# A change to a kernel

A Trainium2 kernel in raw Bass. Each change is traced through the code before it is run; then its result is given, and at the end why.

## The inputs

From the reference program:

~~~python
D_MODEL = 2048
BATCH = 1
SEQ = 256
DEPTH = 1
CHUNK = 64
HEAD_DIM = 64
D_MIX = D_MODEL
A_WIDTH = D_MIX // 4
B_WIDTH = D_MIX // 4
C_WIDTH = D_MIX // 4
D_WIDTH = D_MIX - A_WIDTH - B_WIDTH - C_WIDTH
A_HEADS = A_WIDTH // HEAD_DIM
B_HEADS = B_WIDTH // HEAD_DIM
C_HEADS = C_WIDTH // (2 * HEAD_DIM)
A_DECAY_LORA = 64
A_ICLR_LORA = 64
A_GATE_LORA = 128
B_LEFT_CHUNKS = 8
B_BAND = (B_LEFT_CHUNKS + 1) * CHUNK
REL_CLIP = 128
T5_BUCKETS = 32
T5_MAX_DIST = 128
Q_BLOCK = 128
CONV_WIDTH = 3
N_GROUPS = 4
EXPERTS_PER_GROUP = 8
N_EXPERTS = N_GROUPS * EXPERTS_PER_GROUP
TOP_K_IN_GROUP = 2
EXPERT_HIDDEN = 256
RMS_EPS = 1e-6
RWKV_GN_EPS = 64e-5
SUBLN_EPS = 1e-5
NEG_INF = -1e30
A_COLS = 3 * A_WIDTH + A_DECAY_LORA + A_ICLR_LORA + A_GATE_LORA
B_COLS = 3 * B_WIDTH
C_COLS = 3 * C_WIDTH
D_COLS = 3 * D_WIDTH
IN_COLS = A_COLS + B_COLS + C_COLS + D_COLS
kernel_name = "hybrid_parallel_heads_streaming_encoder"
~~~

The reference program's inputs, by name, type and shape:

~~~text
x: float32 [1, 256, 2048]
w_in: float32 [1, 2048, 6400]
w_out: float32 [1, 2048, 2048]
norm_mix: float32 [1, 2048]
norm_ffn: float32 [1, 2048]
norm_final: float32 [2048]
rwkv_mu: float32 [1, 1792]
rwkv_w0: float32 [1, 512]
rwkv_w2: float32 [1, 64, 512]
rwkv_a0: float32 [1, 512]
rwkv_a2: float32 [1, 64, 512]
rwkv_g2: float32 [1, 128, 512]
rwkv_k_k: float32 [1, 512]
rwkv_k_a: float32 [1, 512]
rwkv_r_k: float32 [1, 8, 64]
rwkv_gn_w: float32 [1, 512]
rwkv_gn_b: float32 [1, 512]
band_rel_bias: float32 [1, 8, 257]
t5_rel_bias: float32 [32, 4]
diff_lambda_q1: float32 [1, 64]
diff_lambda_k1: float32 [1, 64]
diff_lambda_q2: float32 [1, 64]
diff_lambda_k2: float32 [1, 64]
diff_subln_w: float32 [1, 128]
conv_w: float32 [1, 3, 512]
router_group_w: float32 [1, 2048, 4]
router_group_b: float32 [1, 4]
router_expert_w: float32 [1, 2048, 32]
router_expert_b: float32 [1, 32]
expert_w_gate: float32 [1, 32, 2048, 256]
expert_w_up: float32 [1, 32, 2048, 256]
expert_w_down: float32 [1, 32, 256, 2048]
~~~

## The kernel

This version passes the check below. Parts that the changes do not touch are left out, as marked.

~~~python
from contextlib import ExitStack
import math
import numpy as np
import concourse.bass as bass
from concourse import mybir
P = 128
SEQ, DM = 256, 2048
NM = SEQ // P
KT = DM // P
CH = 64
HD = 64
AW = DM // 4
# ... lines 13 to 15 left out
U = 256
NU_IN = IN_COLS // U
NU_OUT = DM // U
NG_IN = 4 * NU_IN
NG = 4 * (NU_IN + NU_OUT)
NA = A_COLS // U
LEAD, NHI = 3, 4
NGR, NEX, EH = 4, 8, 256
NW, NW_LATER = 10, 8
CAP = 64
NPAIR = NEX // 2
ROUNDS = SEQ // CAP
REL = 128
# ... lines 29 to 34 stand in the diff
    starts = [(-255, 15), (-90, 14), (-63, 13), (-45, 12), (-31, 11), (-22, 10), (-15, 9), (-11, 8),
              (-7, 7), (-6, 6), (-5, 5), (-4, 4), (-3, 3), (-2, 2), (-1, 1), (0, 0), (1, 17), (2, 18),
              (3, 19), (4, 20), (5, 21), (6, 22), (7, 23), (8, 24), (12, 25), (16, 26), (23, 27),
              (32, 28), (46, 29), (64, 30), (91, 31)]
    t = np.zeros((T5B, SPAN), np.float32)
    for n, (r, b) in enumerate(starts):
# ... lines 41 to 43 left out
def constants():
    i, j = np.arange(P)[:, None], np.arange(P)[None, :]
    ident = np.eye(P)
    row, col = np.arange(P)[:, None] % CH, np.arange(CH)[None, :]
    gram = np.stack([col > row, col >= row], 1)
    lev0 = (row // 2 == col // 2) & (row % 2 == 1) & (col % 2 == 0)
    levels_t = []
    b = 1
    while b < CH:
        levels_t.append(((col // (2 * b)) == (row // (2 * b))) & (col % (2 * b) >= b) & (row % (2 * b) < b))
        b *= 2
    levels_t = np.stack(levels_t, 1)
    ident64 = row == col
# ... lines 57 to 64 stand in the diff
    ALU, ACT, AX = mybir.AluOpType, mybir.ActivationFunctionType, mybir.AxisListType.X
    ctx = ExitStack()
    with ctx:
        def sb(name, shape, dt=f32):
            return ctx.enter_context(nc.sbuf_tensor(name, shape, dt))
        def sem(name):
            return ctx.enter_context(nc.semaphore(name))
        KB = 256
        parts = ((0, 32), (32, 112), (112, 192))
        arena = [sb(f"arena{lo}", [P, (up - lo) * KB]) for lo, up in parts]
        arena_base = nc.sbuf_base - parts[-1][1] * 1024
        def at_r(name, kb, *shape):
            return nc.alloc_sbuf_tensor_at(name, [P] + list(shape), f32r, offset=arena_base + int(kb * 1024))
        def at(kb, *shape):
            n = int(np.prod(shape))
            part, (lo, up) = next((a, b) for a, b in zip(arena, parts) if b[0] <= kb < b[1])
            assert kb * KB + n <= up * KB
            v = part[:, int((kb - lo) * KB):int((kb - lo) * KB) + n]
            names = " ".join(f"d{i}" for i in range(len(shape)))
            if len(shape) == 1:
                return v
            return v.rearrange(f"p ({names}) -> p {names}", **{f"d{i}": s for i, s in enumerate(shape) if i})
# ... lines 87 to 100 left out
        kk, iclr, kmod = at(138, AT, SEQ), at(142, AT, SEQ), at(146, AT, SEQ)
        bh, kh = iclr, kmod
        AR = at(150, AT, 2, SEQ)
        Gt = at(158, NM, 8, HD)
        nat = at(162, 3, NM, AW)
        biasB, biasC = at(174, 8, 3 * P), at(186, 4, 3 * P)
        NK = at(126, 2, 8, 2, 2, CH)
        X, XT = at(100, 2, 8, CH), at(104, 2, 8, CH)
        T1, CT = at(80, 2, 8, CH), at(96, 2, 8, CH)
        H2 = at(96, NM, 8, HD)
        S = [at(84, AT, 2 * HD), at(86, AT, 2 * HD)]
        Gs, Us = at(146, 8, HD), at(148, 8, HD)
        Yn, ysq = at(120, NM, 8, HD), at(124, 8, HD)
        qB, kB, vB = at(92, AT, SEQ), at(108, AT, SEQ), at(88, NM, AW)
        qC, kC, vC = at(112, AT, SEQ), at(116, AT, SEQ), at(142, NM, AW)
        EX = at(126, 2, 2, 3 * P)
        PT = at(132, 2, 3, P)
        yc, sq_junk = at(135, NM, P), at(136, P)
        Dq = at(150, 2, 3, 2, SEQ)
        Du, Dt = at(137, 2, SEQ + 2), at(139.25, 2, SEQ + 2)
        x2p = at(48, NM, KT, P)
        rw, x2b = at(176, KT, 36), [at(kb, NM, 512) for kb in (184, 188, 180)]
# ... lines 123 to 132 stand in the diff
            nonlocal o
            o += n
            return const[:, o - n:o]
        ident = cut(P)
        m_gram = cut(2 * CH)
        m_levt = cut(6 * CH).rearrange("p (l t) -> p l t", l=6)
# ... lines 139 to 145 stand in the diff
        lora = sb("lora", [P, AW])
        g2 = sb("g2", [P, AW])
        gnw, gnb = lora, g2
        xTn = [t[:, :].rearrange("p (j n) -> p j n", j=2) for t in (lora, g2)]
        hb = lora[:, :].rearrange("p (s n) -> p s n", s=2)
        th = g2[:, :].rearrange("p (s n) -> p s n", s=2)
# ... lines 152 to 158 stand in the diff
        rb = sb("rb", [P, 36])
        st = sb("st", [P, 64])
        bon = sb("bon", [P, NM, 8])
        pend = sb("pend", [P, AT, 4])
        mx, nmx, rsum, rinv = (sb(n, [P, 2, 2, 2]) for n in ("mx", "nmx", "rsum", "rinv"))
        cst = sb("cst", [P, NM, 4])
# ... lines 165 to 173 stand in the diff
        rt = sb("rt", [P, NM, 16])
        keys = sb("keys", [P, NM, (ROUNDS * NGR + 1) * NPAIR])
        ovf = sb("ovf", [P, NP16 + 1])
        ovi = sb("ovi", [P, 1], i32)
        coef = sb("coef", [P, 2, 3])
        Sel = sb("Sel", [P, NM, P])
        gain_tp, gain_pt = at(178.5, KT), sb("gain_pt", [P, KT])
        SelT = sb("SelT", [P, 2, NM, P], f32r)
        ssq = sb("ssq", [P, NM, 4])
        bank = [ctx.enter_context(nc.psum_tensor(f"bank{i}", [P, 512], f32)) for i in range(8)]
        K, PJ = bank[:6], bank[6:]
        def x_bank(b):
            return (K + [PJ[1], K[0]])[b]
        rel_dram = nc.dram_tensor("rel_scratch", [8, 512], f32)
        x2_dram = nc.dram_tensor("x2_scratch", [SEQ, DM], f32)
        t5_dram = nc.dram_tensor("t5_scratch", [4, SPAN], f32)
        x_ld = [sem(f"x_ld{m}") for m in range(NM)]
        gain_ld, par_ld, par2_ld, par3_ld, const_ld = (sem(n) for n in ("gain_ld", "par_ld", "par2_ld", "par3_ld", "const_ld"))
# ... lines 192 to 194 left out
        x2_ld = [sem(f"x2_ld{n}") for n in range(3)]
        x2_st = [sem(f"x2_st{n}") for n in range(4)]
# ... lines 197 to 230 left out
        def wait_unit(eng, i, k, later):
            if later:
                eng.wait_ge(later_ld[k % NW_LATER], (i - NGR) * LAND_LATER + 16 * (k // NW_LATER + 1))
            else:
                n = i * NU_GROUP + k
                halved = n >= NW if n % NW < 4 else n % NW >= 5
                parts = n // NW + 1 + (1 if halved else 0)
                eng.wait_ge(moe_ld[n % NW], 16 * parts)
# ... lines 239 to 266 left out
        def _(sp):
            for m in range(NM):
                sp.dma_start(xs[:, m, :], x_v[m]).then_inc(x_ld[m], 16)
            def moe_unit(g, k, later=False, half=None):
                h, u = k // NUQ, k % NUQ
                dst, ld = ((wslot[k % NW_LATER], later_ld[k % NW_LATER]) if later else
                           (wslot[(g * NU_GROUP + k) % NW], moe_ld[(g * NU_GROUP + k) % NW]))
                src = (wg_v, wu_v)[u % 4 // 2][g][h][u // 4][u % 2] if u < 8 else wd_v[g][h][(u - 8) // 2][u % 2]
                if half is not None:
                    cols_ = slice(half * DM, (half + 1) * DM)
# ... lines 277 to 283 stand in the diff
                    if n >= 2:
                        sp.wait_ge(s["gran_used"], 4 * (n - 2) + 2 * half + 2)
                    dst = ring[:, n % 2, 2 * half:2 * half + 2, :].rearrange("p q c -> p (q c)")
                    if n < NU_IN:
                        dst = dst.rearrange("p (t c) -> p t c", t=KT // 2)
                        src = w_in_v[:, half * (KT // 2):(half + 1) * (KT // 2), order[n] * U:(order[n] + 1) * U]
                    else:
                        nb, kh_ = (n - NU_IN) // 2, (n - NU_IN) % 2
                        t0 = (2 * kh_ + half) * (KT // 4)
                        dst = dst.rearrange("p (t c) -> p t c", t=KT // 4)
                        src = w_out_v[:, t0:t0 + KT // 4, nb * 2 * U:(nb + 1) * 2 * U]
                    sp.dma_start(dst, src).then_inc(ring_ld[n % 2][half], 16)
                if n == NU_IN:
                    sp.wait_ge(s["sm_done"], sm_count(NBH + NCH - 1))
                    for nb in range(3):
                        sp.dma_start(x2b[nb], x_cols[:, :, nb * 512:(nb + 1) * 512]).then_inc(x2_ld[nb], 16)
                if n in (NU_IN + 4, NU_IN + 6):
                    store_x2((n - NU_IN) // 2 - 2)
                if n == NU_IN + 6:
                    sp.wait_ge(s["tx_ps"], 1)
                    sp.wait_ge(s["x2p_done"], NM)
                    sp.wait_ge(x2_st[0], 16)
                    sp.dma_start(x2b[0], x_cols[:, :, 3 * 512:4 * 512]).then_inc(x2_ld[0], 16)
                if NU_IN + 2 <= n < NU_IN + 7:
                    if n == NU_IN + 3:
                        sp.wait_ge(s["ylo_done"], YD1)
                    moe_unit(0, n - NU_IN - 2)
            sp.wait_ge(s["gran_used"], NG - 6)
            moe_unit(0, 5, half=0)
            sp.wait_ge(s["gran_used"], NG - 4)
            moe_unit(0, 5, half=1)
            for k in (8, 9):
                moe_unit(0, k, half=0)
            store_x2(2)
# ... lines 318 to 324 stand in the diff
            for half in range(2):
                for k in range(NW, NW + 4):
                    if half == 0:
                        sp.wait_ge(s["gate_half"], 2 if k < NW + 2 else 4)
                    else:
                        sp.wait_ge(s[used_up(k)], k // 2 + 1)
                    moe_unit(0, k, half=half)
            for g in range(NGR):
                for k in range(NW + 4 if g == 0 else 0, NU_GROUP if g < NGR - 1 else NU_GROUP - 4):
                    sp.wait_ge(s[used_up(k)], (g * NU_GROUP + k) // 2 + 1)
                    moe_unit(g, k)
            for st_ in range(2):
                for part in range(2):
                    for a in range(2):
                        k = NU_GROUP - 4 + 2 * st_ + a
                        sp.wait_ge(s[used_up(k)], ((NGR - 1) * NU_GROUP + k) // 2 + 1)
                        dst, src = (v.rearrange("p (k n) -> p k n", k=2)[:, :, part * 1024:part * 1024 + (512 if st_ + part == 2 else 1024)]
                                    for v in (wslot[((NGR - 1) * NU_GROUP + k) % NW], wd_v[NGR - 1][1][st_][a]))
                        sp.dma_start(dst, src).then_inc(tail_ld[st_][part], 16)
            for a in range(2):
                k = NU_GROUP - 2 + a
                dst, src = (v.rearrange("p (k n) -> p k n", k=2)[:, :, 1536:2048]
                            for v in (wslot[((NGR - 1) * NU_GROUP + k) % NW], wd_v[NGR - 1][1][1][a]))
                sp.dma_start(dst, src).then_inc(ring_ld[0][0], 16)
            sp.wait_ge(s["route_done"], 1)
            more = sp.value_load(ovi[0:1, 0:1], min_val=0, max_val=1)
            with sp.If(more):
                for n in ("low_used", "high_used"):
                    sp.wait_ge(s[n], NGR * NU_GROUP // 2 + CREDIT)
                for nb in range(4):
                    sp.wait_ge(x2_st[nb], 16)
                sp.dma_start(x2o_nat, x2_cols).then_inc(x2o_ld, 16)
                with sp.Fori(1, ROUNDS) as r:
                    with sp.Fori(0, NGR) as j:
                        for k in range(NU_GROUP):
                            sp.wait_ge(s[used_up(k)], (r * NGR + j) * (NU_GROUP // 2) + (k // 2 + 1 + CREDIT - NW_LATER // 2))
                            moe_unit(j, k, True)
            quads = more * (2 * NGR * (ROUNDS - 1)) + 2 * NGR
            for n in ("low_used", "high_used"):
                sp.wait_ge(s[n], quads * (NUQ // 2) + (CREDIT - 2))
            sp.wait_ge(s["ga_ev"], more * (8 * NGR * (ROUNDS - 1) + 4) + 8 * NGR)
            sp.dma_start(gain3, bc(A["norm_final"])).then_inc(gain3_ld, 16)
            for m in range(NM):
                for half in range(2):
                    sp.wait_ge(s[("go", "sq3_done")[m]], 2 * half + (2, 10)[m])
                    part = slice(half * 1024, (half + 1) * 1024)
                    sp.dma_start(out_v[m][:, part], x2n[:, m, part]).then_inc(out_st, 16)
            sp.wait_ge(out_st, 32 * NM)
# ... lines 373 to 375 left out
        def _(pool):
            step = Steps(pool, pool_)
            G = nc.gpsimd
            loads = [
# ... lines 380 to 384 left out
                (lora[0:64, :], A["rwkv_w2"][0]), (lora[64:128, :], A["rwkv_a2"][0]), (g2[:, :], A["rwkv_g2"][0]),
# ... lines 386 to 390 left out
            def rsqrt(t):
                pool.wait_ge(s["var_ready"], step.count.get(s["rstd_done"], 0) + 1)
                half = mhalf[:, 0:1]
                if len(t.shape) == 3:
                    half = half.unsqueeze(2)
                step(G.tensor_tensor(t, t, half.to_broadcast(list(t.shape)), ALU.pow), s["rstd_done"])
            step(G.memset(mhalf[:, :], -0.5))
            step(G.memset(zeros[:, :].bitcast(f32), 0.0), s["pool_ones"])
            step(G.memset(ones[:, :], 1.0), s["pool_ones"])
            rsqrt(st[:, 0:1])
# ... lines 401 to 406 stand in the diff
            pool.dma_start(rel_dram[:, :], relx[:, :]).then_inc(rel_st, 16)
            pool.wait_ge(s["t5_ev"], 1)
            pool.dma_start(t5_dram[:, :], t5x[:, :]).then_inc(rel_st, 16)
            pool.wait_ge(rel_st, 32)
            for m in range(NM):
# ... lines 412 to 420 left out
            for i in range(10):
                if i >= 2:
                    pool.wait_ge(s["t1_ps"], i - 1)
                step(G.tensor_tensor(CT[:, i % 2], NK[:, i % 2, :, 0, 0, :],
                                     m_levt[:, i // 2 + 1:i // 2 + 2, :].to_broadcast([P, 8, CH]), ALU.mult), s["ct_done"])
# ... lines 426 to 453 left out
            pool.dma_start(gain_pt[:, :], A["norm_ffn"].rearrange("l (p t) -> p (l t)", t=KT)).then_inc(par2_ld, 16)
            pool.dma_start(rw[:, :, 0:NGR], A["router_group_w"].rearrange("l (t p) g -> p (l t) g", t=KT)).then_inc(par2_ld, 16)
            pool.dma_start(rw[:, :, NGR:36], A["router_expert_w"].rearrange("l (t p) g -> p (l t) g", t=KT)).then_inc(par2_ld, 16)
# ... lines 457 to 469 left out
        def _(act):
            step = Steps(act, act_)
            A_ = nc.scalar.activation
            def copy(dst, src, signal=None, **kw):
                step(A_(dst, src, ACT.Copy, **kw), signal)
            act.dma_start(const[:, 0:P], A["const"][:, 0:P]).then_inc(const_ld, 16)
# ... lines 476 to 478 left out
            act.wait_ge(const_ld, 16)
# ... lines 480 to 483 left out
            act.dma_start(const[:, P:], A["const"][:, P:]).then_inc(const_ld, 16)
            act.wait_ge(gain_ld, 17)
            A_(gain1, PJ[0][:, 0:KT], ACT.Copy).then_inc(gain_ld, 1)
# ... lines 487 to 498 left out
            def evac(n):
                act.wait_ge(s["gran_used"], 4 * n + 4)
                i = (n - NA) % 6
                src = PJ[n % 2][:, :]
                if n < NA + 6:
                    if i == 0:
                        act.wait_ge(rel_st, 32)
                    dst = B_dst[i]
                elif n < NA + 12:
                    dst = C_dst[i]
                else:
                    if i == 0:
                        act.wait_ge(s["ynat_done"], 2)
                    dst = D_dst[i]
# ... lines 513 to 517 left out
            def split_hi():
# ... lines 519 to 524 left out
                if g >= NHI:
                    act.wait_ge(s["gran_used"], g - NHI + 1)
                A_(hi[:, g % NHI, :], ring[:, n % 2, q, :], ACT.Copy).then_inc(s["hi_done"], 1)
# ... lines 528 to 534 left out
            def keep(n):
                act.wait_ge(s["gran_used"], 4 * n + 4)
# ... lines 537 to 667 left out
            def square_block(nb):
                for m in range(NM):
                    act.wait_ge(s["wo_ev"], 2 * nb + m + 1)
                    cells = slice(32 * nb, 32 * nb + 32)
                    step(A_(x2p[:, m, :, cells], x2b[nb % 3][:, m, :].rearrange("p (t q) -> p t q", t=KT),
                            ACT.Square, accum_out=ssq[:, m, nb:nb + 1]), s["sq_done"])
            def rows_permuted(nb):
                for m in range(NM):
                    copy(x2p[:, m, :, 32 * nb:32 * nb + 32], x2b[nb % 3][:, m, :].rearrange("p (q t) -> p t q", t=KT), s["x2p_done"])
            def logit_rows(nb):
                act.wait_ge(s["tx_ps"], nb + 1)
                if nb >= 1:
                    act.wait_ge(s["lgm_ps"], nb)
                copy(xTn[0], PJ[0][:, :].rearrange("p (j n) -> p j n", j=2), s["txa_ev"])
            for nb in range(3):
                advance(NG_IN + 8 * (nb + 1) - pos["pe"])
                square_block(nb)
                advance(3)
                logit_rows(nb)
# ... lines 687 to 698 stand in the diff
                A_(SelT[:, par], bank[1][:, 0:2 * P].rearrange("p (m n) -> p m n", m=2),
                   ACT.Copy).then_inc(s["selT_ev"], 1)
            def y_high(q, n, dst):
                if isinstance(q, int) and q == 0:
                    act.wait_ge(x2_st[3], 16)
                A_(dst, bank[4 + n][:, :], ACT.Copy).then_inc(s["yg_hi"], 1)
            def quad(q, i, h, first=False, last=False):
                def tanh(st_):
# ... lines 707 to 709 left out
                    A_(th[:, st_, :], bank[7 if last and st_ else 2 + st_][:, 0:EH], ACT.Tanh, scale=coef[:, h, 2:3]).then_inc(s["th_done"], 1)
                def hT_copy(st_):
                    act.wait_ge(s["hT_ps"], q * 2 + (st_ + 1))
                    A_(hT[:, st_], bank[(4, 7)[st_] if last else 0][:, 0:2 * P].rearrange("p (a b) -> p a b", a=2),
                       ACT.Copy).then_inc(s["hT_ev"], 1)
# ... lines 715 to 738 left out
            with act.If(more):
                selT_copy(2 * NGR, 0)
                act.wait_ge(x2o_ld, 16)
                for m in range(NM):
                    A_(x2o[:, m], x2o_nat[:, m, :].rearrange("p (q t) -> p t q", t=KT), ACT.Copy).then_inc(s["x2o_done"], 1)
# ... lines 744 to 766 left out
        def _(pe):
            MM = nc.tensor.matmul
            def T(dst, src):
                return nc.tensor.transpose(dst, src, ident)
            pe.sem_inc(s["low_used"], CREDIT)
            pe.sem_inc(s["high_used"], CREDIT)
            pe.wait_ge(const_ld, 16)
# ... lines 774 to 779 left out
            nc.tensor.transpose(PJ[0][:, 0:KT], gain_nat, ident[0:KT, 0:KT]).then_inc(gain_ld, 1)
# ... lines 781 to 790 left out
            pe.wait_ge(s["pool_ones"], 2)
            def in_granule(n, q):
# ... lines 793 to 802 left out
                for h in range(2):
                    half = slice(h * P, (h + 1) * P)
                    for tt in range(4):
                        t = 4 * q + tt
                        if order[n] in natural:
                            pairs = [(xTr[:, a, t, half], w[:, tt, :]) for a, w in ((0, wh), (1, wh), (0, wl))]
                        else:
                            pairs = [(w[:, tt, half], xTr[:, a, t, :]) for w, a in ((wh, 0), (wh, 1), (wl, 0))]
                        for k, (a, b) in enumerate(pairs):
                            ins = MM(PJ[n % 2][:, h * U:(h + 1) * U], a, b, start=h + q + tt + k == 0,
                                     stop=h == 1 and q == 3 and tt == 3 and k == 2)
                return ins
            def out_granule(n, q):
                nb, kh_ = (n - NU_IN) // 2, (n - NU_IN) % 2
                if kh_ == 0 and q == 0 and nb >= 2:
                    pe.wait_ge(s["wo_ev"], 2 * (nb - 1))
# ... lines 819 to 822 left out
                wl = ring_r[:, n % 2, q, :].rearrange("p (t c) -> p t c", t=2)
                for m in range(NM):
                    o_, tok = K[2 * (nb % 2) + m][:, :], slice(m * P, (m + 1) * P)
                    for tt in range(2):
                        t = 8 * kh_ + 2 * q + tt
# ... lines 828 to 833 stand in the diff
                    g = pos["g"]
                    pos["g"] += 1
                    n, q = divmod(g, 4)
                    pe.wait_ge(s["lo_done"], g + 1)
                    ins = in_granule(n, q) if n < NU_IN else out_granule(n, q)
                    ins.then_inc(s["gran_used"], 1)
            granules(8)
            pe.wait_ge(const_ld, 32)
# ... lines 842 to 847 left out
            for c in range(AT):
                MM(K[c // 2][:, (c % 2) * SEQ:(c % 2 + 1) * SEQ], lora[0:64, c * P:(c + 1) * P], mA[0:64, 12, :],
                   start=True, stop=True)
                MM(K[2 + c // 2][:, (c % 2) * SEQ:(c % 2 + 1) * SEQ], lora[64:128, c * P:(c + 1) * P],
# ... lines 852 to 919 left out
            def xu(i):
# ... lines 921 to 926 left out
                for k in range(8):
                    for a in range(2):
                        x_, t_ = XT[chunk(a), e, k, :], T1[chunk(a), e, k, :]
                        o_ = (chunk(a), slice(k * CH, (k + 1) * CH))
# ... lines 931 to 1031 left out
            def values(i):
                pe.wait_ge(s["pt_ev"], i + 1)
                pt = PT[:, i % 2]
                if i < NBH:
# ... lines 1036 to 1038 left out
                    o_ = K[4 + h // 2 % 2][HD * (h % 2):HD * (h % 2) + HD, :]
# ... lines 1040 to 1042 left out
                    MM(o_[:, P:2 * P], v_[:, 1, :], pt[:, 2, :], start=False, stop=True).then_inc(s["o_ps"], 1)
# ... lines 1044 to 1073 left out
            def keep_clock(k):
                for _ in range(k):
                    MM(bank[0][:, 0:U], ident, const[:, P:P + U], start=True, stop=True)
            def rows_transpose(nb):
                if nb == 0:
                    pe.wait_ge(s["pj_evac"], NU_IN - NA)
# ... lines 1080 to 1094 stand in the diff
                    pe.wait_ge(s["rw_scaled"], 1)
                pe.wait_ge(s["txa_ev"], nb + 1)
                for j in range(4):
                    if j == 2:
# ... lines 1099 to 1105 stand in the diff
                granules(3)
                rows_transpose(nb)
                granules(1)
# ... lines 1109 to 1122 stand in the diff
                pe.wait_ge(s["sel_done"], q + 1)
                for m in range(NM):
                    ins = T(bank[1][:, m * P:(m + 1) * P], Sel[:, m, :])
                ins.then_inc(s["selT_ps"], 1)
            def coefs(hq):
                for a in range(2):
                    for m in range(NM):
                        ins = MM(bank[0][CAP * a:CAP * a + CAP, 0:3], Sel[:, m, CAP * a:CAP * a + CAP],
                                 cwr[:, m, 2 * hq + a, :], start=m == 0, stop=m == NM - 1)
                    ins.then_inc(s["coef_ps"], 1)
            def gather(b, bk, src):
                for k in range(4):
                    t = 4 * b + k
                    for m in range(NM):
                        ins = MM(bk[:, k * P:(k + 1) * P], src[:, m, t, :], Sel[:, m, :], start=m == 0, stop=m == NM - 1)
                ins.then_inc(s["ga_ps"], 1)
            def residual_first():
                for n in range(4):
                    MM(bank[n][:, :].rearrange("p (q t) -> p t q", t=KT), ident, x2p[:, 0, :, 32 * n:32 * n + 32],
                       start=True, stop=False)
            def scatter(par, m, bk, src, on_top=False):
                MM(bk[:, :], SelT[:, par, m, :], src[:, 0, :], start=not on_top, stop=False)
                MM(bk[:, :], SelT[:, par, m, :], src[:, 1, :], start=False, stop=True).then_inc(s["sct_ps"], 1)
            def quad(q, i, h, first=False, last=False, later=False):
                nxt = (h + 1) % 2
                def slot(k):
                    return unit_slot(k if later else i * NU_GROUP + k, later)
                def gate_up(st_, c):
# ... lines 1151 to 1154 left out
                    for t in range(8 * (c % 2), 8 * (c % 2) + 8):
                        if first and st_ == 0 and c == 0 and t % 4 == 0:
                            pe.wait_ge(s["ga_ev"], t // 4 + 1)
# ... lines 1158 to 1171 left out
                def down(st_, k):
# ... lines 1173 to 1212 left out
                if not first:
                    pe.wait_ge(s["ga_ev"], q * 4 + 2)
# ... lines 1215 to 1222 left out
                pe.wait_ge(s["ga_ev"], q * 4 + 4)
# ... lines 1224 to 1256 left out
                else:
# ... lines 1258 to 1262 left out
                    pe.wait_ge(s["ga_ev"], q * 4 + 5)
                    gather(2, bank[1], x2o if later else x2p)
                    down(0, 1)
                    pe.wait_ge(s["ga_ev"], q * 4 + 6)
                    hidden(1)
                    pe.wait_ge(s["ga_ev"], q * 4 + 7)
# ... lines 1269 to 1278 left out
            pe.wait_ge(s["x2p_done"], 8)
# ... lines 1280 to 1286 left out
            with pe.If(more):
# ... lines 1288 to 1294 left out
                for b in range(4):
                    if b >= 2:
                        pe.wait_ge(s["ga_ev"], 8 * NGR + b - 1)
# ... lines 1298 to 1304 left out
                pe.wait_ge(s["ga_ev"], 4 * (2 * NGR * ROUNDS + 1))
# ... lines 1306 to 1313 left out
        def _(v):
            step = Steps(v, dve)
            V = nc.vector
            TT, TS, STT = V.tensor_tensor, V.tensor_scalar, V.scalar_tensor_tensor
# ... lines 1318 to 1322 left out
            half = slice(DM // 2, DM)
# ... lines 1324 to 1327 left out
            v.wait_ge(const_ld, 16)
            v.wait_ge(s["rstd_done"], 2)
            step(TS(diag[:, 1, :], ident, st[:, 1:2], None, ALU.mult), s["diag1_done"])
            def x_low(b):
# ... lines 1332 to 1334 left out
                for j in range(2):
                    t = 2 * b + j
                    STT(xTr[:, 1, t, :], x_bank(b)[:, j * SEQ:(j + 1) * SEQ], gain1[:, t:t + 1],
                        xTr[:, 0, t, :].bitcast(f32), ALU.mult, ALU.subtract).then_inc(s["xlo_done"], 1)
            pos = {"split": 0}
            def split_lo(k):
                for _ in range(k):
# ... lines 1342 to 1345 left out
                    TT(ring_r[:, n % 2, q, :], ring[:, n % 2, q, :], hi[:, g % NHI, :].bitcast(f32),
                       ALU.subtract).then_inc(s["lo_done"], 1)
# ... lines 1348 to 1357 left out
            v.wait_ge(const_ld, 32)
# ... lines 1359 to 1603 left out
            step(TT(yTr[:, 1, 12:14, :], Dq[:, 0, 1], yTr[:, 0, 12:14, :].bitcast(f32), ALU.subtract), s["ylo_done"])
            v.wait_ge(s["yhi_done"], YD1)
            step(TT(yTr[:, 1, 14:16, :], Dq[:, 1, 1], yTr[:, 0, 14:16, :].bitcast(f32), ALU.subtract), s["ylo_done"])
            def residual(nb):
                v.wait_ge(s["gran_used"], NG_IN + 8 * (nb + 1))
                v.wait_ge(x2_ld[nb % 3], 16 * (nb // 3 + 1))
                for m in range(NM):
                    t = x2b[nb % 3][:, m, :]
                    step(TT(t, t, K[2 * (nb % 2) + m][:, :], ALU.add), s["wo_ev"])
            def logit_rows(nb):
                v.wait_ge(s["tx_ps"], nb + 1)
                if nb >= 1:
                    v.wait_ge(s["lgm_ps"], nb)
                step(V.tensor_copy(xTn[1], PJ[1][:, :].rearrange("p (j n) -> p j n", j=2)), s["txb_ev"])
            for nb in range(3):
                split_lo(NG_IN + 8 * (nb + 1) + LEAD - pos["split"])
                residual(nb)
                if nb == 0:
                    v.wait_ge(par2_ld, 16 * 6)
                    step(TT(rw, rw, gain_tp[:, :].unsqueeze(2).to_broadcast([P, KT, 36]), ALU.mult), s["rw_scaled"])
# ... lines 1624 to 1695 stand in the diff
            step(TS(ovf[:, 0:NP16], bank[5][:, 0:NP16], float(CAP), None, ALU.is_gt))
            step(V.tensor_reduce(ovf[:, NP16:NP16 + 1], ovf[:, 0:NP16], AX, ALU.max))
            step(V.tensor_copy(ovi[:, :], ovf[:, NP16:NP16 + 1]), s["route_done"])
            def coef_copy(q, par):
                v.wait_ge(s["coef_ps"], q * 2 + 2)
                TS(coef[:, par, :], bank[0][:, 0:3], 0.5, None, ALU.mult).then_inc(s["coef_half"], 1)
                v.wait_ge(s["coef_half"], q + 1)
                STT(coef[:, par, 0:2], coef[:, par, 0:2], coef[:, par, 2:3], coef[:, par, 2:3].to_broadcast([P, 2]), ALU.mult,
                    ALU.mult).then_inc(s["coef_ev"], 1)
            def add_scattered(n, m, bk, count, end=False):
                v.wait_ge(s["sct_ps"], count)
                t = x2p[:, m, :, 32 * n:32 * n + 32].rearrange("p t q -> p q t")
# ... lines 1708 to 1717 stand in the diff
            def quad(q, i, h, first=False, last=False):
                def gating(st_):
                    v.wait_ge(s["th_done"], q * 2 + (st_ + 1))
                    b = bank[7 if last and st_ else 2 + st_]
                    STT(hb[:, st_, :], th[:, st_, :], 1.0, b[:, 0:EH], ALU.add, ALU.mult).then_inc(s["h_half"], 1)
                    v.wait_ge(s["h_half"], q * 2 + (st_ + 1))
                    STT(hb[:, st_, :], hb[:, st_, :], coef[:, h, st_:st_ + 1], b[:, EH:2 * EH], ALU.mult,
# ... lines 1725 to 1729 left out
                if not last:
                    v.wait_ge(s["ga_ps"], q * 4 + 4)
# ... lines 1732 to 1741 left out
                adds(3)
                if not last:
                    coef_copy(q + 1, (h + 1) % 2)
                gating(1)
                if not last:
                    for b in range(4):
# ... lines 1748 to 1755 stand in the diff
                if q == 1:
                    v.wait_ge(s["route_done"], 1)
                    more = v.value_load(ovi[0:1, 0:1], min_val=0, max_val=1)
                quad(q, q // 2, q % 2, q == 0, q == 2 * NGR - 1)
            with v.If(more):
                select(4 * NGR)
                coef_copy(2 * NGR, 0)
                for b in range(4):
                    xg_scaled(2 * NGR, b, bank[b % 2])
# ... lines 1765 to 1773 left out
            def variance3(m):
                v.wait_ge(s["sq3_done"], 4 * (m + 1))
                step(V.tensor_reduce(st[:, m:m + 1], ssq[:, m, :], AX, ALU.add))
# ... lines 1777 to 1780 left out
            for n in range(4):
# ... lines 1782 to 1784 left out
                STT(x2n[:, 0, cols_], bank[n][:, :], st[:, 0:1], gain3[:, cols_], ALU.mult, ALU.mult).then_inc(s["go"], 1)
# ... lines 1786 to 1806 left out
~~~

## The check

Each version is built for the chip and then run in the instruction-level simulator with its race detector on. The run must end, and the outputs must be finite and agree with the reference within bounds. A version can fail by a data race, a semaphore race, a deadlock, NaN or inf, wrong values, a read of memory that it has not written, or a refusal by the build. The simulator fills memory that was never written with NaN and refuses most reads of bytes that still belong to an earlier tile. The race detector takes semaphore waits and drains, with what follows from them, as order. Queue order serves between TensorE's matmuls and transposes, except in the row-tile case below; on another engine it does not order a compute instruction's write after an earlier compute instruction's read, whatever the distance. It also counts as data races, when nothing orders them, two engines on one PSUM bank and 32-partition quadrant, reads included; two matmuls from different row tiles of one tiling mode into one bank and quadrant; and two Pool instructions in which different Q7 cores both read or both write the same 16 partitions, the cores being counted from each operand's start partition. A wait on an engine's compute instruction covers its earlier compute instructions. Most reads of SBUF or PSUM bytes last written under another tensor's name are refused, padding included.

## Change 1, to the kernel above

~~~diff
--- before.py
+++ after.py
@@ -29,6 +29,7 @@
 T5B = 32
 SPAN = SEQ + P
 NEG = -1e30
+TINY = float(np.finfo(np.float32).tiny)
 LAM_INIT = 0.8 - 0.6 * math.exp(-0.3 * 0)
 DECAY_C = math.exp(-0.5)
 def t5_onehot():
@@ -57,8 +58,9 @@
     headones = (i // HD) == (j // HD)
     before = i < j
     slot = np.broadcast_to(np.arange(1, CAP + 1), (P, CAP))
-    down = np.broadcast_to(np.arange(NEX, 0, -1), (P, NEX))
-    parts = [ident, gram.reshape(P, -1), levels_t.reshape(P, -1), lev0, ident64, headones, before, slot, down]
+    e = np.arange(NEX)
+    ahead = np.broadcast_to(np.where(e[None, :] < e[:, None], 0.0, TINY).reshape(1, -1), (P, NEX * NEX))
+    parts = [ident, gram.reshape(P, -1), levels_t.reshape(P, -1), lev0, ident64, headones, before, slot, ahead]
     return np.concatenate([np.asarray(a, np.float32) for a in parts], 1)
 def build(nc, A, out):
     f32, f32r, i32 = mybir.dt.float32, mybir.dt.float32r, mybir.dt.int32
@@ -123,10 +125,10 @@
         xg, yg = at(176, KT, P), at_r("yg", 184, 2, 2, 512)
         yg2, sq_dump, x2n, gain3 = at_r("yg2", 160, 2, 2, 512), at(144, 512), at(112, NM, DM), at(176, DM)
         x2z = at(128, DM)
-        e32 = at(178.75, NM, NGR, NEX)
+        e32, diff = at(182, NM, NGR, NEX), at(182.25, NM, NEX, NEX)
         x2o_nat, x2o = at(80, NM, DM), at(96, NM, KT, P)
         wslot = [at(kb, KT * U) for kb in (64, 112, 128, 144, 160, 16, 0, 32, 80, 96)]
-        NCONST = 2 * CH + 8 * CH + 3 * P + CAP + NEX
+        NCONST = 2 * CH + 8 * CH + 3 * P + CAP + NEX * NEX
         const = sb("const", [P, NCONST])
         o = 0
         def cut(n):
@@ -139,7 +141,7 @@
         hT = const[:, P:P + 512].rearrange("p (s k n) -> p s k n", s=2, k=2)
         m_lev0, ident64 = cut(CH), cut(CH)
         headones, before, slot_ix = cut(P), cut(P), cut(CAP)
-        down8 = cut(NEX)
+        ahead = cut(NEX * NEX).rearrange("p (a b) -> p a b", a=NEX)
         mu, omu = sb("mu", [P, 14]), sb("omu", [P, 14])
         w0h, a0h = sb("w0h", [P, AT]), sb("a0h", [P, AT])
         k_k, k_a, ok_a, r_k = sb("k_k", [P, AT]), sb("k_a", [P, AT]), sb("ok_a", [P, AT]), sb("r_k", [P, AT])
@@ -152,7 +154,7 @@
         cw = sb("cw", [P, 3, AT])
         lam = sb("lam", [P, 8])
         subw = sb("subw", [P, 2 * HD])
-        ones = sb("ones", [P, P])
+        ones, before_b = (sb(n, [P, P], mybir.dt.bfloat16) for n in ("ones", "before_b"))
         mhalf = sb("mhalf", [P, 1])
         zeros = sb("zeros", [P, P], f32r)
         t5t = sb("t5t", [T5B, 4])
@@ -165,9 +167,9 @@
         lg = sb("lg", [P, NM, 36])
         goh = sb("goh", [P, NM, NGR])
         NP16 = NGR * NPAIR
-        pm = sb("pm", [P, NM, NP16])
+        pm = sb("pm", [P, NM, NP16], mybir.dt.bfloat16)
         in_pair = sb("in_pair", [P, NM, NPAIR])
-        esel, ep, eq = (at(kb, NM, NEX) for kb in (178.5625, 178.625, 178.6875))
+        esel, ep, ahead_e, ahead_g = (at(kb, NM, n) for kb, n in ((182.75, NEX), (182.8125, NEX), (182.875, NEX), (182.9375, NGR)))
         oh, oh2 = (sb(n, [P, NM, NEX]) for n in ("oh", "oh2"))
         cwr = sb("cwr", [P, NM, NPAIR, 3])
         e_dif = sb("e_dif", [P, NM, NGR + NEX])
@@ -277,7 +279,7 @@
                     dst, src = dst[:, cols_], src[:, cols_]
                 sp.dma_start(dst, src).then_inc(ld, 16)
             def store_x2(nb):
-                sp.wait_ge(s["wo_ev"], NM * (nb + 1))
+                sp.wait_ge(s["wo_ev"], NM * (nb + 1) + nb // 3)
                 sp.dma_start(x2_cols[:, :, nb * 512:(nb + 1) * 512], x2b[nb % 3]).then_inc(x2_st[nb], 16)
             for n in range(NU_IN + NU_OUT):
                 for half in range(2):
@@ -318,7 +320,7 @@
             sp.wait_ge(s["gran_used"], NG - 2)
             for k in (6, 7):
                 moe_unit(0, k, half=0)
-            sp.wait_ge(s["gran_used"], NG)
+            sp.wait_ge(s["gran_used"], NG + 1)
             for k in range(6, NW):
                 moe_unit(0, k, half=1)
             store_x2(3)
@@ -401,6 +403,8 @@
             rsqrt(st[:, 1:2])
             for dst, src in loads:
                 pool.dma_start(dst, src).then_inc(par_ld, 16)
+            pool.wait_ge(const_ld, 32)
+            step(G.tensor_copy(before_b[:, :], before), s["pool_ones"])
             pool.dma_start(rb[:, 0:NGR], bc(A["router_group_b"][0])).then_inc(par2_ld, 16)
             pool.dma_start(rb[:, NGR:36], bc(A["router_expert_b"][0])).then_inc(par2_ld, 16)
             pool.wait_ge(s["relx_done"], 3)
@@ -687,12 +691,21 @@
                 advance(1)
                 rows_permuted(nb)
             advance(NG - pos["pe"])
-            square_block(3)
-            logit_rows(3)
+            act.wait_ge(s["wo_ev"], 7)
+            A_(x2p[:, 0, :, 96:128], x2b[0][:, 0, :].rearrange("p (t q) -> p t q", t=KT), ACT.Square,
+               accum_out=ssq[:, 0, 3:4]).then_inc(s["sq_done"], 1)
+            act.wait_ge(s["lgm_ps"], 3)
+            act.wait_ge(s["txb_ev"], 3)
+            for m in range(NM):
+                act.wait_ge(s["tx_ps"], 4 + m)
+                for b in range(2):
+                    half = slice(b * U, (b + 1) * U)
+                    A_((lora, g2)[m][:, half], PJ[m][:, half], ACT.Copy).then_inc(s["txa_ev"], 1)
+            act.wait_ge(s["sq_done"], 8)
             rows_permuted(3)
-            act.wait_ge(s["logit_dif"], 1)
+            act.wait_ge(s["logit_dif"], 2)
             step(A_(e_dif[:, :, NGR:], e_dif[:, :, NGR:], ACT.Exp), s["exp_done"])
-            act.wait_ge(s["logit_dif"], 2)
+            act.wait_ge(s["logit_dif"], 3)
             step(A_(e_dif[:, :, 0:NGR], e_dif[:, :, 0:NGR], ACT.Exp), s["exp_done"])
             def selT_copy(q, par):
                 act.wait_ge(s["selT_ps"], q + 1)
@@ -828,6 +841,8 @@
                         MM(o_, yTr[:, 0, t, tok], wh[:, tt, :], start=t == 0, stop=False)
                         MM(o_, yTr[:, 1, t, tok], wh[:, tt, :], start=False, stop=False)
                         ins = MM(o_, yTr[:, 0, t, tok], wl[:, tt, :], start=False, stop=t == KT - 1)
+                    if g == NG - 1 and m == 0:
+                        ins.then_inc(s["gran_used"], 1)
                 return ins
             def granules(k):
                 for _ in range(k):
@@ -1080,15 +1095,15 @@
                 else:
                     pe.wait_ge(s["txa_ev"], nb)
                     pe.wait_ge(s["txb_ev"], nb)
-                if nb == 3:
-                    pe.wait_ge(s["wo_ev"], 6)
-                    keep_clock(3)
                 for m in range(NM):
-                    if nb == 3 and m == 1:
-                        keep_clock(1)
                     pe.wait_ge(s["wo_ev"], 2 * nb + m + 1)
                     for j in range(4):
-                        ins = T(PJ[j // 2][:, (j % 2) * SEQ + m * P:(j % 2) * SEQ + (m + 1) * P], x2b[nb % 3][:, m, j * P:(j + 1) * P])
+                        if nb == 3 and m == 1 and j == 2:
+                            pe.wait_ge(s["wo_ev"], 9)
+                        o_ = PJ[m][:, j * P:(j + 1) * P] if nb == 3 else PJ[j // 2][:, (j % 2) * SEQ + m * P:(j % 2) * SEQ + (m + 1) * P]
+                        ins = T(o_, x2b[nb % 3][:, m, j * P:(j + 1) * P])
+                    if nb == 3 and m == 0:
+                        ins.then_inc(s["tx_ps"], 1)
                 ins.then_inc(s["tx_ps"], 1)
             def logits(nb):
                 if nb == 0:
@@ -1099,7 +1114,7 @@
                         pe.wait_ge(s["txb_ev"], nb + 1)
                     for m in range(NM):
                         ins = MM(K[4 + m][:, 0:36], xTn[j // 2][:, j % 2, m * P:(m + 1) * P], rw[:, 4 * nb + j, :],
-                                 start=nb == 0 and j == 0, stop=nb == 3 and j == 3)
+                                 start=nb == 0 and j == 0, stop=False)
                 ins.then_inc(s["lgm_ps"], 1)
             granules(NG_IN + 8 - pos["g"])
             for nb in range(3):
@@ -1109,14 +1124,19 @@
                 logits(nb)
                 granules(4)
             rows_transpose(3)
-            keep_clock(2)
-            logits(3)
-            keep_clock(14)
-            pe.wait_ge(s["logit_dif"], 3)
+            for m in range(NM):
+                for j in range(4):
+                    if j % 2 == 0:
+                        pe.wait_ge(s["txa_ev"], 4 + 2 * m + j // 2)
+                    ins = MM(K[4 + m][:, 0:36], (lora, g2)[m][:, j * P:(j + 1) * P], rw[:, 12 + j, :], start=False, stop=j == 3)
+                ins.then_inc(s["lgm_ps"], 1)
+            keep_clock(7)
+            pe.wait_ge(s["logit_dif"], 1)
+            pe.wait_ge(s["pool_ones"], 3)
             R = bank[1]
-            MM(R[:, 0:NP16], before, pm[:, 0, :], start=True, stop=True)
+            MM(R[:, 0:NP16], before_b[:, :], pm[:, 0, :], start=True, stop=True)
             MM(R[:, NP16:2 * NP16], ones[:, :], pm[:, 0, :], start=True, stop=False)
-            MM(R[:, NP16:2 * NP16], before, pm[:, 1, :], start=False, stop=True).then_inc(s["rank_ps"], 1)
+            MM(R[:, NP16:2 * NP16], before_b[:, :], pm[:, 1, :], start=False, stop=True).then_inc(s["rank_ps"], 1)
             MM(bank[5][:, 0:NP16], ones[:, :], pm[:, 0, :], start=True, stop=False)
             MM(bank[5][:, 0:NP16], ones[:, :], pm[:, 1, :], start=False, stop=True).then_inc(s["total_ps"], 1)
             def sel_transpose(q):
@@ -1624,72 +1644,88 @@
                 split_lo(min(3, NG - pos["split"]))
                 logit_rows(nb)
             split_lo(NG - pos["split"])
-            residual(3)
-            logit_rows(3)
+            v.wait_ge(s["gran_used"], NG)
+            v.wait_ge(x2_ld[0], 32)
+            t = x2b[0]
+            step(TT(t[:, 0, :], t[:, 0, :], K[2][:, :], ALU.add), s["wo_ev"])
+            v.wait_ge(s["gran_used"], NG + 1)
+            for half in (slice(0, 256), slice(256, 512)):
+                step(TT(t[:, 1, half], t[:, 1, half], K[3][:, half], ALU.add), s["wo_ev"])
+            t = t[:, 1, :].rearrange("p (t q) -> p t q", t=KT)
+            V.tensor_tensor_reduce(x2p[:, 1, :, 96:128], t, t, 1.0, 0.0, ALU.mult, ALU.add, ssq[:, 1, 3:4]).then_inc(s["sq_done"], 1)
             rstd = st[:, 0:NM]
             v.wait_ge(s["sq_done"], 8)
             step(V.tensor_reduce(rstd, ssq[:, :, :], AX, ALU.add))
             step(TS(rstd, rstd, 1.0 / DM, 1e-6, ALU.mult, ALU.add), s["var_ready"])
             step(V.memset(keys[:, :, ROUNDS * NP16:], -1.0))
+            v.wait_ge(x2_st[2], 16)
+            v.wait_ge(s["x2p_done"], 6)
             v.wait_ge(s["rstd_done"], step.count[s["var_ready"]])
-            step(V.tensor_copy(cwr[:, :, :, 2:3],
-                               rstd.unsqueeze(2).unsqueeze(3).to_broadcast([P, NM, NPAIR, 1])))
-            v.wait_ge(s["lgm_ps"], 4)
             for m in range(NM):
+                v.wait_ge(s["lgm_ps"], 4 + m)
                 step(STT(lg[:, m, :], K[4 + m][:, 0:36], rstd[:, m:m + 1], rb[:, :], ALU.mult, ALU.add))
             def b4(t, n):
                 return t.to_broadcast([P, NM, n])
             def r(i):
                 return rt[:, :, i:i + 1]
-            def first_max(dst, val, best, n):
-                step(TT(eq[:, :, 0:n], val, b4(best, n), ALU.is_equal))
-                step(TT(eq[:, :, 0:n], eq[:, :, 0:n], down8[:, NEX - n:NEX].unsqueeze(1).to_broadcast([P, NM, n]),
-                        ALU.mult))
-                step(V.tensor_reduce(r(15), eq[:, :, 0:n], AX, ALU.max))
-                step(TT(dst, eq[:, :, 0:n], b4(r(15), n), ALU.is_equal))
+            def rank(dst, val, n):
+                d, square = diff[:, :, 0:n, 0:n], [P, NM, n, n]
+                step(TT(d, val.unsqueeze(2).to_broadcast(square), val.unsqueeze(3).to_broadcast(square), ALU.subtract))
+                step(TT(d, d, ahead[:, 0:n, 0:n].unsqueeze(1).to_broadcast(square), ALU.is_ge))
+                step(V.tensor_reduce(dst, d, AX, ALU.add))
             lgg = lg[:, :, 0:NGR]
-            step(V.tensor_reduce(r(0), lgg, AX, ALU.max))
-            first_max(goh[:, :, :], lgg, r(0), NGR)
+            rank(ahead_g, lgg, NGR)
+            step(TS(goh[:, :, :], ahead_g, 0.0, None, ALU.is_equal))
             e_all = lg[:, :, NGR:36].rearrange("p m (g e) -> p m g e", g=NGR)
             step(TT(e32[:, :, :, :], e_all, goh[:, :, :].unsqueeze(3).to_broadcast([P, NM, NGR, NEX]), ALU.mult))
             step(V.tensor_reduce(esel[:, :, :], e32[:, :, :, :].rearrange("p m g e -> p m e g"), AX, ALU.add))
-            step(V.tensor_reduce(r(1), esel[:, :, :], AX, ALU.max))
-            step(TT(e_dif[:, :, NGR:], esel[:, :, :], b4(r(1), NEX), ALU.subtract), s["logit_dif"])
-            step(TT(e_dif[:, :, 0:NGR], lgg, b4(r(0), NGR), ALU.subtract), s["logit_dif"])
-            v.wait_ge(s["exp_done"], 1)
-            epv = e_dif[:, :, NGR:]
-            step(V.tensor_reduce(r(4), epv, AX, ALU.max))
-            first_max(oh[:, :, :], epv, r(4), NEX)
-            step(STT(ep[:, :, :], oh[:, :, :], -2.0, epv, ALU.mult, ALU.add))
-            step(V.tensor_reduce(r(5), ep[:, :, :], AX, ALU.max))
-            first_max(oh2[:, :, :], ep[:, :, :], r(5), NEX)
-            step(TT(ep[:, :, :], oh[:, :, :], oh2[:, :, :], ALU.add))
-            step(V.tensor_reduce(in_pair[:, :, :], ep[:, :, :].rearrange("p m (q e) -> p m q e", e=2), AX, ALU.max))
+            rank(ahead_e, esel, NEX)
+            step(V.tensor_reduce(in_pair[:, :, :], ahead_e.rearrange("p m (q e) -> p m q e", e=2), AX, ALU.min))
+            step(TS(in_pair[:, :, :], in_pair[:, :, :], 1.5, None, ALU.is_lt))
             step(TT(pm[:, :, :].rearrange("p m (g q) -> p m g q", g=NGR),
                     goh[:, :, :].unsqueeze(3).to_broadcast([P, NM, NGR, NPAIR]),
                     in_pair[:, :, :].unsqueeze(2).to_broadcast([P, NM, NGR, NPAIR]), ALU.mult), s["logit_dif"])
-            v.wait_ge(s["exp_done"], 2)
-            step(V.tensor_reduce(r(2), e_dif[:, :, 0:NGR], AX, ALU.add))
+            step(V.tensor_reduce(r(1), esel[:, :, :], AX, ALU.max))
+            step(TT(e_dif[:, :, NGR:], esel[:, :, :], b4(r(1), NEX), ALU.subtract), s["logit_dif"])
+            step(V.tensor_reduce(r(0), lgg, AX, ALU.max))
+            step(TT(e_dif[:, :, 0:NGR], lgg, b4(r(0), NGR), ALU.subtract), s["logit_dif"])
             def select(col):
                 cols_ = slice(col, col + 2) if isinstance(col, int) else bass.ds(col, 2)
                 TT(Sel[:, :, :].rearrange("p m (a c) -> p m a c", a=2),
                    slot_ix[:, 0:CAP].unsqueeze(1).unsqueeze(1).to_broadcast([P, NM, 2, CAP]),
                    keys[:, :, cols_].unsqueeze(3).to_broadcast([P, NM, 2, CAP]),
                    ALU.is_equal).then_inc(s["sel_done"], 1)
+            def xg_scaled(q, b, bk):
+                v.wait_ge(s["ga_ps"], q * 4 + (b + 1))
+                TT(xg[:, 4 * b:4 * b + 4, :], bk[:, :].rearrange("p (t n) -> p t n", t=4),
+                   gain_pt[:, 4 * b:4 * b + 4].unsqueeze(2).to_broadcast([P, 4, P]), ALU.mult).then_inc(s["ga_ev"], 1)
             v.wait_ge(s["rank_ps"], 1)
             step(STT(keys[:, :, 0:NP16], bank[1][:, 0:2 * NP16].rearrange("p (m g) -> p m g", m=2), 1.0, pm[:, :, :],
                      ALU.add, ALU.mult), s["keys_done"])
             select(0)
+            epv = e_dif[:, :, NGR:]
+            step(TS(oh[:, :, :], ahead_e, 0.0, None, ALU.is_equal))
+            step(TS(oh2[:, :, :], ahead_e, 1.0, None, ALU.is_equal))
+            v.wait_ge(s["exp_done"], 1)
+            step(V.tensor_reduce(r(4), epv, AX, ALU.max))
+            step(TT(ep[:, :, :], oh2[:, :, :], epv, ALU.mult))
+            step(V.tensor_reduce(r(5), ep[:, :, :], AX, ALU.add))
+            v.wait_ge(s["exp_done"], 2)
+            step(V.tensor_reduce(r(2), e_dif[:, :, 0:NGR], AX, ALU.add))
+            step(TT(r(6), r(4), r(5), ALU.add))
             step(V.reciprocal(r(3), r(2)))
-            step(TT(r(6), r(4), r(5), ALU.add))
             step(V.reciprocal(r(7), r(6)))
+            xg_scaled(0, 0, bank[0])
             step(STT(r(7), r(7), 4.0, r(3), ALU.mult, ALU.mult))
             step(TT(r(8), r(4), r(7), ALU.mult))
             step(TT(r(9), r(5), r(7), ALU.mult))
             step(TT(oh[:, :, :], oh[:, :, :], b4(r(8), NEX), ALU.mult))
             step(TT(oh2[:, :, :], oh2[:, :, :], b4(r(9), NEX), ALU.mult))
+            step(V.tensor_copy(cwr[:, :, :, 2:3],
+                               rstd.unsqueeze(2).unsqueeze(3).to_broadcast([P, NM, NPAIR, 1])))
             step(TT(cwr[:, :, :, 0:2], oh[:, :, :].rearrange("p m (q e) -> p m q e", e=2),
                     oh2[:, :, :].rearrange("p m (q e) -> p m q e", e=2), ALU.add), s["cw_done"])
+            xg_scaled(0, 1, bank[1])
             for n in range(1, ROUNDS):
                 step(TS(keys[:, :, n * NP16:(n + 1) * NP16], keys[:, :, 0:NP16], -float(CAP) * n, None, ALU.add))
             v.wait_ge(s["total_ps"], 1)
@@ -1708,10 +1744,6 @@
                 dst = x2n[:, m, n * 512:(n + 1) * 512] if end else t
                 natural_ = "p (q t) -> p q t"
                 TT(dst.rearrange(natural_, t=KT) if end else dst, t, bk[:, :].rearrange(natural_, t=KT), ALU.add).then_inc(s["sct_ev"], 1)
-            def xg_scaled(q, b, bk):
-                v.wait_ge(s["ga_ps"], q * 4 + (b + 1))
-                TT(xg[:, 4 * b:4 * b + 4, :], bk[:, :].rearrange("p (t n) -> p t n", t=4),
-                   gain_pt[:, 4 * b:4 * b + 4].unsqueeze(2).to_broadcast([P, 4, P]), ALU.mult).then_inc(s["ga_ev"], 1)
             def y_low(q, n, buf):
                 v.wait_ge(s["yg_hi"], q * 4 + (n + 1))
                 TT(buf[:, 1, :], bank[4 + n][:, :], buf[:, 0, :].bitcast(f32), ALU.subtract).then_inc(s["yg_lo"], 1)
@@ -1748,8 +1780,7 @@
                         xg_scaled(q + 1, b, bank[(1, 0, 1, 1)[b]])
                 for n in range(2):
                     y_low(q, n, yg[:, n])
-            v.wait_ge(x2_st[2], 16)
-            for b in range(4):
+            for b in (2, 3):
                 xg_scaled(0, b, bank[(0, 1, 6, 7)[b]])
             coef_copy(0, 0)
             for q in range(2 * NGR):
~~~

### Trace

1. The diff in order.
- Constants: `TINY` is added, and `down` (8 columns) becomes `ahead` (64 columns).
- Scratch: `e32`, `diff`, `esel`, `ep`, `ahead_e`, `ahead_g` sit at 182 to 183 KiB. `ones`, `before_b`, `pm` are bf16.
- SP: `store_x2(3)` waits `wo_ev` 9, and the last ring overwrite waits `gran_used` NG+1.
- Pool: waits `const_ld` 32 and copies `before` to `before_b`, which is `pool_ones` 3.
- ACT: the last square is split, with four half copies from PJ into `lora`/`g2` on `txa_ev`. `logit_dif` waits become 2 and 3.
- PE: an extra `gran_used` increment, last transposes by token half, last logits by `m`, bf16 rank matmuls.
- DVE: last residual in three adds, one square, rank by comparison, softmax sums moved later, `xg_scaled(0,0)` and `(0,1)` moved earlier.

2. Constant width. The cuts take 128 + 128 + 384 + 64 + 64 + 128 + 128 + 64 + 64 = 1152. `NCONST` is 128 + 512 + 384 + 64 + 64 = 1152. They agree. `hT` still spans gram and levels only.

3. Space. The arena takes 192 KiB of the roughly 208 KiB that the Trainium skill's SBUF page leaves, so 16384 bytes remain.
- const 4608, lora and g2 4096: 8704.
- rb 144, st 256, bon 64, pend 64, four maxima 128, cst 32: 9392.
- mu/omu 112, w0h/a0h 32, k_k group 64, cw 48, lam 32, subw 512: 10192.
- ones and before_b 512, mhalf 4, zeros 512, t5t 16: 11236.
- lg 288, goh 32, pm 64, in_pair 32, oh/oh2 128, cwr 96, e_dif 96, rt 128: 12100.
- keys 544, ovf 68, ovi 4, coef 24, Sel 1024, gain_pt 64, SelT 2048, ssq 32: 15908.

Rounding each to 32 bytes adds about 252, giving 16160. That fits. Net growth is 224 − 64 = 160 bytes. Lines 87 to 100 are left out, so an allocation there would cut the margin.

4. Extra `gran_used`. At g = NG−1 the count is NG−1. After the m=0 group of `K[2]` it is NG, and after the whole granule NG+1. DVE waits NG, then adds `K[2]` while PE writes `K[3]`: different banks. It waits NG+1 before reading `K[3]`. t = 8+6+1 = 15 closes the m=0 group, so `K[2]` is final. Is `g` bound in `out_granule`? Its opening lines 819 to 822, which form `wh`, are left out; nothing printed contradicts it. SP's overwrite moved to NG+1, while NG−2, NG−4, NG−6 mean the same as before.

5. `wo_ev`. Blocks 0 to 2 give 6, then 7 (m=0), 8 (m=1 columns 0:256), 9 (256:512). PE waits 7 for m=0, 8 for j=0,1 and 9 before j=2. Columns j*128 for j=0,1 end at 256, so the split matches. `store_x2(3)` waits 8 + 3//3 = 9, while nb=2 still gives 6.

6. PJ reuse. PE enters nb=3 after `txa_ev` 3 and `txb_ev` 3, so both banks are evacuated. m=0 fills PJ[0] and raises `tx_ps` to 4; m=1 fills PJ[1] and raises it to 5. ACT reads PJ[0] after 4 while PE writes bank 7. No bank is shared. ACT writes `lora` and `g2` after `lgm_ps` 3 (PE reads over) and `txb_ev` 3 (DVE's write over).

7. Last logits. The half copies make `txa_ev` 4, 5, 6, 7. PE waits 4+2m+j//2: 4, 5, 6, 7. The operand is features by tokens of half m against `rw[:, 12 + j, :]`, the correct product. `lgm_ps` becomes 4, then 5; DVE reads bank 4 after 4 while PE writes bank 5, and bank 5 after 5. Only the first matmul in each bank starts its group, so sums continue.

8. Squares. `sq_done` gets 6 from the blocks, 1 from ACT and 1 from DVE. Could DVE's increment satisfy an earlier ACT count? It follows NG+1, hence PE's `logits(2)`, hence ACT's third `txa_ev`, queued after `square_block(2)`. Everything downstream waits 8. DVE and ACT write different halves of `x2p` and different `ssq` columns; `rows_permuted(3)` waits 8 before overwriting either. The `tensor_tensor_reduce` operands have shape [P,16,32], both inputs from the same start partition. The Trainium skill does not give its signature.

9. Scratch over `x2b[2]` (180 to 184). Its readers are the store (`x2_st[2]`), `rows_permuted(2)` (`x2p_done` 6), the squares (`sq_done` 8), and PE's transposes (`tx_ps` 3 in DVE's `logit_rows(2)`). All are waited before the first `diff` write. Spans: e32 182 to 182.25, diff to 182.75, esel to 182.8125, ep to 182.875, ahead_e to 182.9375, ahead_g to 182.96875. None overlaps.

10. Rank arithmetic. `d[a,b]` = val[b] − val[a]. For b<a the threshold is 0, so a tie counts; for b≥a it is TINY, so a tie and the diagonal do not. The sum is the position with ties to the lower index, as `first_max` gave. A pair is used when its minimum is below 1.5, rank 0 or 1. Distinct logits of ordinary size differ by far more than TINY. Weights: r(4) is the maximum, r(5) the exponential at rank 1, with the same formula afterwards.

11. `logit_dif`: pm 1, expert difference 2, group difference 3. PE waits 1 and ACT waits 2 and 3. PE then overwrites `bank[5]`; count 1 follows DVE's read of it. `pool_ones` 3 covers `before_b`, and Pool's copy reads `const` after `const_ld` 32. All rank matmul operands are bf16 0/1 values, exact, into fp32 PSUM. Another use of `ones` in left-out lines cannot be ruled out.

12. Deadlock question: `xg_scaled(0, 0, bank[0])` waits `ga_ps` 1 before `cw_done`. If PE ran `coefs(0)` before `gather(0)`, a cycle would form. The PE order is in lines 1280 to 1286, left out. But `coefs` writes `bank[0][:, 0:3]`, and `coef_copy(0, 0)` comes after DVE has read gather 0 from `bank[0]` both before and after the change. A coefs placed first would be overwritten by gather 0, so gather 0 must come first. `xg_scaled(0,1)` comes after `cw_done`, so a coefs between the gathers is harmless too. Of DVE, ACT's `rows_permuted(3)` needs only events already produced.

13. Early `xg` writes. b=0 writes 176 to 178 over `rw`; its PE readers ended at `lgm_ps` 5, already waited. b=1 writes 178 to 180 over the end of `rw` and over `gain_tp`, whose use ended at `rw_scaled`. Scratch at 182 is overwritten only by b=3, after `cw_done`. `ga_ev` still rises in the order 0, 1, 2, 3. `cwr` column 2 is filled before `cw_done`, and `st` is unchanged by then.

14. Weighing. No certain fault was found. The riskiest access is the early `xg_scaled(0, 0, bank[0])`, closed by the shared `bank[0]` and the place of `coef_copy(0, 0)`; second is the scratch in `x2b[2]`, closed by `v.wait_ge(x2_st[2], 16)` and `v.wait_ge(s["x2p_done"], 6)`. Residual risk lies in left-out lines and the narrow space margin. The forecast is a pass.

Verdict before the run: it passes the check (chance of passing: 80 in 100).

### Result

The version passed the check.

## Why change 1 passed

A near version failed with a data race:

~~~text
PsumBankConflict: PSUM bank conflict (core 0): PE WRITE(bank6) and the earlier Activation READ(bank6) both use PSUM bank 6, partitions 0-31, and nothing orders them: the earlier instruction is Activation instruction #311 and engine PE is only synchronized with Activation instructions through #309.
Prior Instruction I-1640 : ACT Activation wait:S[tx_ps]>=4 out=[dt.float32@lora_set:[[512, 128], [256, 2], [1, 128]]] in=[dt.float32@bank6_set:[[512, 128], [256, 2], [1, 128]], 0, 1, 0] func=ActivationFunctionType.Copy  update:S[txa_ev]++1
[cut]
~~~

From that version to this one (the hunks that bear on the fault; 2 others are left out):

~~~diff
--- before.py
+++ after.py
@@ -700,6 +700,6 @@
                 act.wait_ge(s["tx_ps"], 4 + m)
                 for b in range(2):
-                    A_(xTn[b][:, :, m * P:(m + 1) * P], PJ[b][:, :].rearrange("p (j n) -> p j n", j=2)[:, :, m * P:(m + 1) * P],
-                       ACT.Copy).then_inc(s["txa_ev"], 1)
+                    half = slice(b * U, (b + 1) * U)
+                    A_((lora, g2)[m][:, half], PJ[m][:, half], ACT.Copy).then_inc(s["txa_ev"], 1)
             act.wait_ge(s["sq_done"], 8)
             rows_permuted(3)
@@ -1101,5 +1101,6 @@
                         if nb == 3 and m == 1 and j == 2:
                             pe.wait_ge(s["wo_ev"], 9)
-                        ins = T(PJ[j // 2][:, (j % 2) * SEQ + m * P:(j % 2) * SEQ + (m + 1) * P], x2b[nb % 3][:, m, j * P:(j + 1) * P])
+                        o_ = PJ[m][:, j * P:(j + 1) * P] if nb == 3 else PJ[j // 2][:, (j % 2) * SEQ + m * P:(j % 2) * SEQ + (m + 1) * P]
+                        ins = T(o_, x2b[nb % 3][:, m, j * P:(j + 1) * P])
                     if nb == 3 and m == 0:
                         ins.then_inc(s["tx_ps"], 1)
@@ -1128,6 +1129,5 @@
                     if j % 2 == 0:
                         pe.wait_ge(s["txa_ev"], 4 + 2 * m + j // 2)
-                    ins = MM(K[4 + m][:, 0:36], xTn[j // 2][:, j % 2, m * P:(m + 1) * P], rw[:, 12 + j, :],
-                             start=False, stop=j == 3)
+                    ins = MM(K[4 + m][:, 0:36], (lora, g2)[m][:, j * P:(j + 1) * P], rw[:, 12 + j, :], start=False, stop=j == 3)
                 ins.then_inc(s["lgm_ps"], 1)
             keep_clock(7)
~~~

The weak place is the last block, where ACT evacuates token half m=0 while PE still transposes m=1. The fix is `o_ = PJ[m][:, j * P:(j + 1) * P] if nb == 3 else ...`. Half 0 lies wholly in `PJ[0]` (bank 6) and half 1 in `PJ[1]` (bank 7). After `tx_ps` 4, ACT reads only bank 6 and PE writes only bank 7, while ACT reads bank 7 only after `tx_ps` 5.

The near version used `PJ[j // 2]` for both halves. Its ACT copy, `wait:S[tx_ps]>=4` on `bank6_set`, could meet PE's m=1 transposes, whose waits are on `wo_ev` and none on that copy. The message says PE knew ACT only through #309, while the read was #311. Disjoint columns do not help: the message and the Trainium skill's PSUM page both count conflicts by bank and 32-partition quadrant.

The copies and the logits matmuls change with it: `(lora, g2)[m][:, half]` on ACT and `(lora, g2)[m][:, j * P:(j + 1) * P]` on PE. So `txa_ev` 4 to 7 still covers each pair of column blocks. On entry, `pe.wait_ge(s["txa_ev"], nb)` and `pe.wait_ge(s["txb_ev"], nb)` with nb = 3 keep PE off both banks until block 2 is evacuated.

On a chip. No chip run of this version is shown, and a pass in the simulator leaves that open.

The trace in hindsight. The forecast was right. Step 6 decided it: "ACT reads PJ[0] after 4 while PE writes bank 7. No bank is shared." Step 7 matched the copies to the logits through `txa_ev` 4 to 7. The sums recount: 1152 constant columns, 15908 bytes of printed small tensors, 160 bytes of net growth.

Step 14 ranked the early `xg_scaled(0, 0, bank[0])` as riskiest, while the near run broke at the place closed by step 6. Step 3 (an unseen allocation), step 4 (`g` inside `out_granule`), step 11 (other uses of `ones`) and step 12 (PE's order of `coefs` and `gather`) leaned on left-out lines. The pass settles those doubts for the build and the simulator, including the `tensor_tensor_reduce` signature left open in step 8.

To carry over. When an evacuation is split so that it starts before the producer has finished, check that, where nothing orders the two, the part being read and the part still being written lie in different PSUM banks or 32-partition quadrants, not merely in different columns, and that the copies and later matmuls follow the new layout.
